# A change to a kernel

A Trainium2 kernel in Tile. Each change is traced through the code before it is run; then its result is given, and at the end why.

## The inputs

From the reference program:

~~~python
D_MODEL = 1024
BATCH = 1
SEQ = 256
DEPTH = 2
HEAD_DIM = 64
D_MIX = D_MODEL
D_FF = 2752
EPS = 1e-6
NEG_INF = -1e30
BLOCK = 128
CONV_CH = D_MODEL // 2
CONV_WIDTH = 31
SWA_Q_HEADS = (D_MIX - CONV_CH) // HEAD_DIM
SWA_KV_HEADS = 2
SWA_GROUP = SWA_Q_HEADS // SWA_KV_HEADS
SWA_WINDOW = 128
EVEN_IN = 2 * CONV_CH + (SWA_Q_HEADS + 2 * SWA_KV_HEADS) * HEAD_DIM
DIL_HEADS = 8
DIL_PAIRS = ((128, 1), (512, 4), (2048, 16))
POOL_CH = D_MIX - DIL_HEADS * HEAD_DIM
POOL_SIZES = (2, 4, 8, 16)
POOL_GROUP = POOL_CH // len(POOL_SIZES)
ODD_IN = 3 * DIL_HEADS * HEAD_DIM + POOL_CH
N_EVEN = (DEPTH + 1) // 2
N_ODD = DEPTH // 2
CTX_LEN = 256
GRID_W = 64
ROPE_THETA = 10000.0
NEG_INF_2 = -1e30
NA_HEADS = 8
NA_WIN_H = 8
NA_WIN_W = 16
DIFF_HEADS = 4
DIFF_QK_DIM = 64
DIFF_V_DIM = 128
DENSE_BLOCK = 128
SWA_Q_HEADS_2 = 16
SWA_KV_HEADS_2 = 4
SWA_BLOCK = 128
PEER_HEADS = 8
PEER_NKEYS = 128
PEER_EXPERTS = PEER_NKEYS * PEER_NKEYS
PEER_QDIM = 256
PEER_TOPK = 16
def setup_inputs(seed=0):
    out = dict(first_inputs(seed))
    for name, value in second_inputs(seed + 1).items():
        if name != "x":
            out[name + "_2"] = value
    return out
def setup_inputs(seed=0):
    import zlib
    import numpy as np
    out = dict(_drawn_inputs(seed))
    spreads = {}
    factors = {'ev_conv_b': 2.997,
     'ev_ln_b': 5.692,
     'ev_q_norm_g': 7.985,
     'ev_k_norm_g': 8.0,
     'ev_sinks': 8.0,
     'od_q_norm_g': 8.0,
     'od_k_norm_g': 8.0,
     'b_mod_2': 3.36,
     'norm1_g_2': 7.694,
     'norm2_g_2': 5.63,
     'na_rpb_2': 8.0,
     'diff_lambda_2': 6.382,
     'diff_subln_g_2': 7.201,
     'swa_sink_2': 8.0}
    for name, (base, spread) in spreads.items():
        noise = np.random.default_rng([zlib.crc32(name.encode()), seed]).standard_normal(out[name].shape)
        drawn = base * np.exp(spread * noise) if base else spread * noise
        out[name] = __import__('jax').numpy.asarray(drawn.astype(out[name].dtype))
    for name, factor in factors.items():
        out[name] = (out[name] * factor).astype(out[name].dtype)
    return out
~~~

## The kernel

This version passes the check below. Parts that the changes do not touch are left out, as marked.

~~~python
import numpy as np
import concourse.bass as bass
import concourse.tile as tile
from concourse import mybir
F = mybir.dt.float32
R = mybir.dt.float32r
I32 = mybir.dt.int32
U32 = mybir.dt.uint32
AF = mybir.ActivationFunctionType
OP = mybir.AluOpType
AX = mybir.AxisListType
PSUM = bass.MemoryType.PSUM
D, S, P, KD = 1024, 256, 128, 8
FF = 2752
FT = (FF + P - 1) // P
EPS = 1e-6
NEG = -1e30
BIG = 3e38
LAM0 = 0.8 - 0.6
NE = 16384
RING0, RING1 = 32, 64
BG = 0
def _pm(v):
    v = np.asarray(v)
    return np.moveaxis(v.reshape(-1, P), -1, 0)
def _mt(w):
    k, n = w.shape
    return w.reshape(k // P, P, n // P, P).transpose(1, 2, 0, 3).reshape(P, -1)
def _rt(w):
    k, n = w.shape
    return w.reshape(k // P, P, n).transpose(1, 0, 2).reshape(P, -1)
def _pair_cols(w, nh):
    k = w.shape[0]
    return w.reshape(k, 2, nh // 2, 64).transpose(0, 2, 1, 3).reshape(k, nh * 64)
def _gqa_cols(w):
    k = w.shape[0]
    return w.reshape(k, 2, 2, 4, 64).transpose(0, 1, 3, 2, 4).reshape(k, 1024)
VEC = {}
def _vecs(i):
    cols, at = [], 0
    def put(name, a):
        nonlocal at
        a = np.ascontiguousarray(a).reshape(P, -1)
        VEC[name] = (at, a.shape[1])
        at += a.shape[1]
        cols.append(a)
# ... lines 47 to 60 left out
    return np.concatenate(cols, axis=1)
CON = {}
def _consts():
    cols, at = [], 0
    def put(name, a):
        nonlocal at
        a = np.asarray(a, np.float32).reshape(P, -1)
        CON[name] = (at, a.shape[1])
        at += a.shape[1]
        cols.append(a)
# ... lines 71 to 78 left out
    t = np.arange(S)
    row, col = (t // 64).astype(np.float32), (t % 64).astype(np.float32)
    inv = np.float32(10000.0) ** (-np.arange(0, 32, 2, dtype=np.float32) / np.float32(32))
    ar, ac = row[:, None] * inv, col[:, None] * inv
    ang = np.concatenate([ar, ar, ac, ac], axis=-1).astype(np.float32)
    cos, sin = np.cos(ang), np.sin(ang)
    sign = np.where((np.arange(64) % 32) < 16, -1.0, 1.0)
    ct, st = cos.T, (sin * sign).T
    ct, st = np.concatenate([ct, ct]), np.concatenate([st, st])
    put("cos", ct)
    put("sin", st)
    put("cos8", ct * 0.125)
    put("sin8", st * 0.125)
    put("iota16", np.tile(np.arange(16), (P, 1)))
    put("iota", np.tile(p, (P, 1)))
    return np.concatenate(cols, axis=1)
MSK = ("ev", "odm", "odc", "win")
def _masks():
    d = np.arange(S)[:, None] - np.arange(S)[None, :]
    ev = np.where((d >= 0) & (d < 128), 0.0, NEG)
    c = (((d >= 0) & (d <= 128)) * 1.0 + ((d >= 0) & (d % 4 == 0)) + ((d >= 0) & (d % 16 == 0)))
    odm = np.where(c > 0, 0.0, NEG)
    win = np.where(np.abs(d) <= 128, 0.0, NEG)
    m = np.stack([ev, odm, c, win])
    m = m.reshape(4, 2, P, S).transpose(2, 0, 1, 3).reshape(P, -1)
    cnt = np.stack([1.0 / np.minimum(np.arange(1, S + 1), w) for w in (2, 4, 8, 16)])
    cnt = np.broadcast_to(cnt.reshape(1, -1), (P, 4 * S))
    return np.concatenate([m, cnt], axis=1).astype(np.float32)
def _na_bias(rpb):
    t = np.arange(S)
    r, c = t // 64, t % 64
    cs = np.clip(c - 8, 0, 48)
    dr = r[None, :] - r[:, None] + 7
    dc = c[None, :] - c[:, None] + 15
    ok = (c[None, :] >= cs[:, None]) & (c[None, :] < cs[:, None] + 16)
    b = np.where(ok[None], rpb[:, dr, np.clip(dc, 0, 30)], np.float32(NEG)).astype(rpb.dtype)
    return b.reshape(8, 2, P, S).transpose(2, 0, 1, 3).reshape(P, -1)
def prep(i):
    i = {k: np.asarray(v) for k, v in i.items()}
    a = {}
    a["vec"] = _vecs(i)
    a["con"] = _consts()
    a["msk"] = _masks()
    a["nab"] = _na_bias(i["na_rpb_2"][0])
    a["row"] = np.concatenate([i["ev_sinks"][0], i["swa_sink_2"][0], i["diff_lambda_2"][0].reshape(-1)])[None, :]
    a["xT"] = _rt(i["x"][0].T)
    a["cT"] = _rt(i["ctx_2"][0].T)
    g = i["ffn_w_gate"].reshape(4, KD, P, FF).transpose(0, 2, 1, 3)
    u = i["ffn_w_up"].reshape(4, KD, P, FF).transpose(0, 2, 1, 3)
    gu = np.stack([g, u], axis=2)
    n = FF // P * P
    body = gu[..., :n].reshape(4, P, 2, KD, n // P, P).transpose(0, 1, 4, 2, 3, 5).reshape(4, P, -1)
    tail = gu[..., n:].reshape(4, P, -1)
    a["gu"] = np.concatenate([body, tail], axis=2).reshape(4 * P, -1)
    a["dn"] = i["ffn_w_down"].reshape(4 * FF, D)
    w = i["ev_w_in"][0]
    a["evw"] = _mt(np.concatenate([w[:, :1024], _pair_cols(w[:, 1024:1536], 8), w[:, 1536:]], axis=1))
    w = i["ev_w_out"][0]
    a["evo"] = _mt(np.concatenate([w[:512], w[512:].reshape(2, 4, 64, D).transpose(1, 0, 2, 3).reshape(512, D)]))
    w = i["od_w_in"][0]
    a["odw"] = np.concatenate([_mt(w[:, :1024]), _rt(w[:, 1024:1536]), _mt(w[:, 1536:])], axis=1)
    a["odo"] = _mt(i["od_w_out"][0])
    a["plw"] = i["od_pool_w"][0].transpose(1, 0, 2).reshape(P, -1)
    w = i["w_in_even_2"][0]
    a["e2w"] = np.concatenate([_mt(w[:, :1024]), _rt(w[:, 1024:1536]), _mt(w[:, 1536:2560]), _rt(w[:, 2560:])], axis=1)
    a["e2o"] = _mt(i["w_out_even_2"][0])
    w = i["w_in_odd_2"][0]
    a["o2w"] = np.concatenate([_mt(_gqa_cols(w[:, :1024])), _mt(w[:, 1024:1280]), _rt(w[:, 1280:])], axis=1)
    a["o2o"] = _mt(_gqa_cols(i["w_out_odd_2"][0].T).T)
    a["wmod"] = np.concatenate([_mt(x) for x in i["w_mod_2"]])
    a["wq"] = np.concatenate([_mt(x) for x in i["peer_wq_2"]])
    k = i["peer_keys_2"]
    a["keys"] = k.reshape(2, 16, P, P).transpose(0, 3, 1, 2).reshape(2 * P, -1)
    a["pu"] = i["peer_u_2"][0]
    a["ut"] = i["peer_u_2"].reshape(2, P, P, KD, P).transpose(0, 4, 2, 3, 1).reshape(2 * P, -1)
    a["pv"] = i["peer_v_2"].reshape(2 * NE, D)
    return {n: np.ascontiguousarray(x) for n, x in a.items()}
class Chain:
    def __init__(self, name, ppool, ps):
        self.name, self.ppool, self.ps = name, ppool, ps
        self.cls = {}
    def use(self, pool, **bufs):
        for c, n in bufs.items():
            self.cls[c.strip("_")] = (pool, n)
        return self
class Kern:
    def __init__(self, tc, ap, out, dbg=None):
        self.tc, self.nc, self.ap, self.out, self.dbg = tc, tc.nc, ap, out, dbg or {}
        self.n = 0
    def nm(self, s):
        self.n += 1
        return f"{s}{self.n}"
    def tap(self, name, ap):
        if name in self.dbg:
            self.nc.sync.dma_start(self.dbg[name], ap)
    def const(self, shape, dt=F, name=None):
        return self.cpool.tile(shape, dt, name=name or self.nm("c"))
    def t(self, ch, cls, shape, dt=F):
        n = int(np.prod(shape[1:]))
        lim = {"8": 2048, "4": 1024, "2": 512, "1": 256, "u": 288, "s": 16, "r": 1024, "k": 1024, "g": 128, "H": 1024, "L": 1024, "a": 256}[cls]
        assert n <= lim, (cls, shape)
        pool, bufs = ch.cls[cls]
        tl = pool.tile([P, lim], dt, name=self.nm(ch.name + cls), tag=ch.name + cls, bufs=bufs)
        v = tl[:, :n]
        if len(shape) == 3:
            v = v.rearrange("p (a b) -> p a b", a=shape[1])
        elif len(shape) == 4:
            v = v.rearrange("p (a b c) -> p a b c", a=shape[1], b=shape[2])
        return v
    def t8(self, ch, dt=F):
        if "8" in ch.cls:
            v = self.t(ch, "8", [P, KD, S], dt)
            return [v[:, k, :] for k in range(KD)]
        v = [self.t(ch, "4", [P, 4, S], dt) for _ in range(2)]
        return [v[k // 4][:, k % 4, :] for k in range(KD)]
    def p(self, ch, n=512):
        tl = ch.ppool.tile([P, 512], F, name=self.nm(ch.name + "p"), tag=ch.name + "p", bufs=ch.ps)
        return tl[:, :n]
    def vec(self, name, i=0, n=1):
        at, _ = VEC[name]
        return self.vt[:, at + i:at + i + n]
    def con(self, name):
        at, n = CON[name]
        return self.ct[:, at:at + n]
    def wt(self, ch, src, rows=P):
        nc = self.nc
        n = src.shape[-1]
        raw = self.t(ch, "r", [P, 1024])
        L = self.t(ch, "L", [P, 1024], R)
        H = self.t(ch, "H", [P, 1024], R)
        f = raw[:rows, :n]
        nc.sync.dma_start(f, src)
        nc.scalar.copy(H[:rows, :n], f)
        nc.vector.tensor_tensor(out=L[:rows, :n], in0=f, in1=H[:rows, :n].bitcast(F), op=OP.subtract)
        return H, L
    def mm3(self, out, w, x, first=True, last=True, skip=False):
        (wh, wl), (xh, xl) = w, x
        mm = self.nc.tensor.matmul
        mm(out, wh, xh, start=first, stop=False, skip_group_check=skip)
        mm(out, wh, xl, start=False, stop=False, skip_group_check=skip)
        mm(out, wl, xh, start=False, stop=last, skip_group_check=skip)
    def split(self, src, H, L, eng=None):
        self.nc.scalar.copy(H, src)
        self.nc.vector.tensor_tensor(out=L, in0=src, in1=H.bitcast(F), op=OP.subtract)
    def mtiles(self, ch, w, ms, x, evac, col0=0, kd=KD):
        xH, xL = x
        ms = list(ms)
        for i in range(0, len(ms), 2):
            grp = ms[i:i + 2]
            ps = self.p(ch)
            for j, m in enumerate(grp):
                c = col0 + m * kd * P
                H, L = self.wt(ch, w[:, c:c + kd * P])
                o = ps[:, j * S:(j + 1) * S]
                for k in range(kd):
                    sl = slice(k * P, (k + 1) * P)
                    self.mm3(o, (H[:, sl], L[:, sl]), (xH[k], xL[k]), k == 0, k == kd - 1)
            for j, m in enumerate(grp):
                evac(m, ps[:, j * S:(j + 1) * S])
    def rtiles(self, ch, w, col0, n, x, evac):
        xH, xL = x
        per = 1024 // n
        pss = [self.p(ch) for _ in range(2)]
        for i in range(KD // per):
            c = col0 + i * 1024
            H, L = self.wt(ch, w[:, c:c + 1024])
            for tt in range(2):
                ts = slice(tt * P, (tt + 1) * P)
                for j in range(per):
                    k = i * per + j
                    sl = slice(j * n, (j + 1) * n)
                    o = pss[tt][:, :n]
                    mm = self.nc.tensor.matmul
                    mm(o, xH[k][:, ts], H[:, sl], start=k == 0, stop=False)
                    mm(o, xL[k][:, ts], H[:, sl], start=False, stop=False)
# ... lines 254 to 256 left out
    def rstd(self, ch, ps, scale):
        nc = self.nc
        n = ps.shape[-1]
        v, r, q = (self.t(ch, "1", [P, n]) for _ in range(3))
        nc.scalar.activation(r, ps, AF.Abs_reciprocal_sqrt, bias=self.eps, scale=scale)
        nc.scalar.activation(v, ps, AF.Identity, bias=self.eps, scale=scale)
        nc.scalar.activation(q, r, AF.Square)
        nc.vector.scalar_tensor_tensor(out=v, in0=v, scalar=-0.5, in1=q, op0=OP.mult, op1=OP.mult)
        nc.vector.scalar_tensor_tensor(out=r, in0=v, scalar=1.5, in1=r, op0=OP.add, op1=OP.mult)
        return r
    def sumsq(self, ch, srcs, w):
        ps = self.p(ch, S)
        for i, s in enumerate(srcs):
            q = self.t(ch, "1", [P, S])
            self.nc.scalar.activation(q, s, AF.Square)
            self.nc.tensor.matmul(ps, w, q, start=i == 0, stop=i == len(srcs) - 1)
        return ps
    def norm(self, ch, x, a, sh=None, keep=False):
        nc = self.nc
        r = self.rstd(ch, self.sumsq(ch, [x[:, k, :] for k in range(KD)], self.con("ones")), 1.0 / D)
        H, L = self.t8(ch, R), self.t8(ch, R)
        h = self.t8(ch) if keep else None
        for k in range(KD):
            t = h[k] if keep else self.t(ch, "1", [P, S])
            nc.vector.scalar_tensor_tensor(out=t, in0=x[:, k, :], scalar=a[:, k:k + 1], in1=r, op0=OP.mult, op1=OP.mult)
            if sh is not None:
                nc.scalar.activation(t, t, AF.Identity, bias=sh[:, k:k + 1])
            self.split(t, H[k], L[k])
        return (H, L, h) if keep else (H, L)
    def axpy(self, x, ps, s):
        self.nc.vector.scalar_tensor_tensor(out=x, in0=ps, scalar=s, in1=x, op0=OP.mult, op1=OP.add)
    def ffn(self, ch, x, fi, a):
# ... lines 289 to 293 left out
        def down(m, rows, gH, gL):
            H, L = self.wt(ch, dn[fi * FF + m * P:fi * FF + m * P + rows, :], rows)
            for j in range(KD):
                o = acc[j // 2][:, (j % 2) * S:(j % 2 + 1) * S]
                sl = slice(j * P, (j + 1) * P)
                self.mm3(o, (H[:rows, sl], L[:rows, sl]), (gH[:rows], gL[:rows]),
                         m == 0 and j % 2 == 0, m == FT - 1 and j % 2 == 1, skip=True)
        for m in range(FT):
            rows = min(P, FF - m * P)
            ps = self.p(ch)
            for g in range(2):
                c = m * 2 * KD * P + g * KD * rows
                H, L = self.wt(ch, gu[fi * P:(fi + 1) * P, c:c + KD * rows])
# ... lines 307 to 320 left out
        for j in range(KD):
            self.axpy(x[:, j, :], acc[j // 2][:, (j % 2) * S:(j % 2 + 1) * S], 0.5)
    def probs(self, ch, q, segs, sink=None, mult=None, causal=False, norm=True):
        nc = self.nc
        ns = len(segs)
# ... lines 326 to 378 left out
    def transP(self, ch, Pt, ns, causal=False):
# ... lines 380 to 389 left out
                    nc.tensor.transpose(ps[:, st * S + qt * P:st * S + (qt + 1) * P], Pt[:, qt, c:c + P], self.con("ident"))
# ... lines 391 to 398 left out
    def pv(self, out, pT, vs):
        n = len(pT)
        for i, ((pt, q0), v) in enumerate(zip(pT, vs)):
            self.nc.tensor.matmul(out[:, q0 * P:], v, pt[:, q0 * P:], start=i == 0, stop=i == n - 1)
    def heads(self, ch, specs, oH, oL, tile0):
        for j, pair in enumerate(specs):
            po = self.p(ch, S)
            for s, sp in enumerate(pair):
                Pt = self.probs(ch, sp["q"], sp["segs"], sp.get("sink"), sp.get("mult"), sp.get("causal", False))
                pT = self.transP(ch, Pt, len(sp["segs"]), sp.get("causal", False))
                self.pv(po[s * 64:(s + 1) * 64, :], pT, sp["vs"])
            self.split(po, oH[tile0 + j], oL[tile0 + j])
    def headnorm(self, ch, ps, g, scale=None):
        nc = self.nc
        r = self.rstd(ch, self.sumsq(ch, [ps], self.con("blk")), 1.0 / 64)
        return r
    def bcast_mask(self, ch, i, cls="2"):
        m = self.t(ch, cls, [P, 2, S])
        self.nc.sync.dma_start(m, self.ap["msk"][:, i * 512:(i + 1) * 512].rearrange("p (a b) -> p a b", a=2))
        return m
    def even1(self, ch, x, a):
        nc = self.nc
        W = self.ap["evw"]
        h = self.norm(ch, x, a)
        val, u = {}, {}
        def ev_val(m, ps):
            val[m] = self.t(ch, "1", [P, S])
            nc.scalar.copy(val[m], ps)
        def ev_gate(m, ps):
            g = self.t(ch, "1", [P, S])
            nc.scalar.activation(g, ps, AF.Sigmoid)
            u[m - 4] = self.t(ch, "u", [P, 30 + S])
            nc.gpsimd.memset(u[m - 4][:, :30], 0.0)
            nc.vector.tensor_tensor(out=u[m - 4][:, 30:], in0=val[m - 4], in1=g, op=OP.mult)
# ... lines 433 to 435 left out
        def hn(dst, key, g):
            def f(m, ps):
                r = self.headnorm(ch, ps, g)
                dst[m] = self.t(ch, "1", [P, S])
                nc.vector.scalar_tensor_tensor(out=dst[m], in0=ps, scalar=g, in1=r, op0=OP.mult, op1=OP.mult)
            return f
# ... lines 442 to 468 left out
        ps = self.p(ch, S)
        for c in range(4):
            nc.tensor.matmul(ps, self.con("ones"), cv[c], start=c == 0, stop=c == 3)
        mu = self.t(ch, "1", [P, S])
        nc.scalar.activation(mu, ps, AF.Copy, scale=1.0 / 512)
        for c in range(4):
            nc.vector.tensor_tensor(out=cv[c], in0=cv[c], in1=mu, op=OP.subtract)
        r = self.rstd(ch, self.sumsq(ch, cv, self.con("ones")), 1.0 / 512)
        for c in range(4):
            nc.vector.tensor_tensor(out=cv[c], in0=cv[c], in1=r, op=OP.mult)
            nc.scalar.activation(cv[c], cv[c], AF.Silu, bias=self.vec("ln_b", c), scale=self.vec("ln_g", c))
            self.split(cv[c], oH[c], oL[c])
        self.mtiles(ch, self.ap["evo"], range(8), (oH, oL), lambda m, ps: self.axpy(x[:, m, :], ps, 1.0))
    def odd1(self, ch, x, a):
        nc = self.nc
        W = self.ap["odw"]
        h = self.norm(ch, x, a)
        q, kk, u = {}, {}, {}
        def hn(dst, g):
            def f(m, ps):
                r = self.headnorm(ch, ps, g)
                dst[m] = self.t(ch, "1", [P, S])
                nc.vector.scalar_tensor_tensor(out=dst[m], in0=ps, scalar=g, in1=r, op0=OP.mult, op1=OP.mult)
            return f
        gq = self.t(ch, "s", [P, 1])
        nc.vector.tensor_scalar(gq, self.vec("od_q_norm_g"), 0.125, None, op0=OP.mult)
        self.mtiles(ch, W, range(0, 4), h, hn(q, gq))
        self.mtiles(ch, W, range(4, 8), h, hn(kk, self.vec("od_k_norm_g")))
        v = self.t(ch, "4", [P, 2, 512])
        self.rtiles(ch, W, 8192, 512, h, lambda tt, ps: nc.scalar.copy(v[:, tt, :], ps))
        def ev_u(m, ps):
            u[m] = self.t(ch, "1", [P, S])
            nc.scalar.copy(u[m], ps)
        self.mtiles(ch, W, range(4), h, ev_u, col0=12288)
        oH, oL = self.t8(ch, R), self.t8(ch, R)
        mask, mult = self.bcast_mask(ch, 1), self.bcast_mask(ch, 2)
        cnt = self.t(ch, "4", [P, 4, S])
        nc.sync.dma_start(cnt, self.ap["msk"][:, 2048:3072].rearrange("p (a b) -> p a b", a=4))
        specs = []
        for j in range(4):
            pair = []
            for s in range(2):
                b = slice(s * 64, (s + 1) * 64)
                hh = 2 * j + s
                pair.append(dict(q=q[j][b], segs=[(kk[4 + j][b], mask)], mult=mult, causal=True,
                                 vs=[v[:, t, hh * 64:(hh + 1) * 64] for t in range(2)]))
            specs.append(pair)
        self.heads(ch, specs, oH, oL, 0)
        plw = self.wt(ch, self.ap["plw"])
        for g in range(4):
# ... lines 519 to 521 left out
            while d < w:
                n = self.t(ch, "1", [P, S])
                nc.gpsimd.tensor_copy(n[:, :d], s[:, :d])
                nc.vector.tensor_tensor(out=n[:, d:], in0=s[:, d:], in1=s[:, :S - d], op=OP.add)
                s = n
                d *= 2
            nc.vector.tensor_tensor(out=s, in0=s, in1=cnt[:, g, :], op=OP.mult)
            nc.vector.tensor_tensor(out=s, in0=s, in1=u[g], op=OP.subtract)
            pH, pL = self.t(ch, "1", [P, S], R), self.t(ch, "1", [P, S], R)
            self.split(s, pH, pL)
            ps = self.p(ch, S)
            sl = slice(g * P, (g + 1) * P)
            self.mm3(ps, (plw[0][:, sl], plw[1][:, sl]), (pH, pL))
            t = self.t(ch, "1", [P, S])
            nc.vector.tensor_scalar(t, ps, self.vec("pool_scale", g), None, op0=OP.mult)
            self.split(t, oH[4 + g], oL[4 + g])
        self.mtiles(ch, self.ap["odo"], range(8), (oH, oL), lambda m, ps: self.axpy(x[:, m, :], ps, 1.0))
    def modsetup(self):
        self.sc = self.const([P, KD, 2])
        self.nc.scalar.activation(self.sc.rearrange("p a b -> p (a b)"), self.vec("c", 0, 16), AF.Silu)
        self.mod = [(self.const([P, 2, 6, KD]), self.const([P, 2, 2, KD])) for _ in range(2)]
    def modulation(self, ch, l):
        nc = self.nc
        mod, ga = self.mod[l]
        ps = self.p(ch)
        for m in range(48):
            raw = self.t(ch, "r", [P, 1024])
            nc.sync.dma_start(raw, self.ap["wmod"][l * P:(l + 1) * P, m * 1024:(m + 1) * 1024])
            for k in range(KD):
                nc.tensor.matmul(ps[:, 2 * m:2 * m + 2], raw[:, k * P:(k + 1) * P], self.sc[:, k, :], start=k == 0,
                                 stop=k == KD - 1)
        for t in range(2):
            nc.vector.tensor_tensor(out=mod[:, t].rearrange("p a b -> p (a b)"),
                                    in0=ps[:, :96].rearrange("p (m t) -> p t m", t=2)[:, t, :],
                                    in1=self.vec("b_mod", l * 48, 48), op=OP.add)
            for i, (nm, c) in enumerate((("norm1", 1), ("norm2", 4))):
                nc.vector.scalar_tensor_tensor(out=ga[:, t, i], in0=mod[:, t, c], scalar=1.0,
                                               in1=self.vec(nm, l * KD, KD), op0=OP.add, op1=OP.mult)
    def rope(self, ch, ps, cos, sin):
        nc = self.nc
        t0 = self.t(ch, "1", [P, S])
        nc.scalar.copy(t0, ps)
        p2 = self.p(ch, S)
        nc.tensor.matmul(p2, self.con("perm"), t0, start=True, stop=True)
        b = self.t(ch, "1", [P, S])
        nc.vector.tensor_tensor(out=b, in0=p2, in1=self.con(sin), op=OP.mult)
        nc.vector.tensor_tensor(out=t0, in0=t0, in1=self.con(cos), op=OP.mult)
        o = self.t(ch, "1", [P, S])
        nc.vector.tensor_tensor(out=o, in0=t0, in1=b, op=OP.add)
        return o
    def e2_proj(self, ch, h, rope):
        nc = self.nc
        W = self.ap["e2w"]
        d = {}
        kv = None if rope else [self.t(ch, "k", [P, 4, S]) for _ in range(2)]
        def cp(key, scale, dst=None):
            def f(m, ps):
                o = self.t(ch, "1", [P, S]) if dst is None else dst[:, m % 4, :]
                nc.scalar.activation(o, ps, AF.Copy, scale=scale)
                d[key, m % 4] = o
            return f
        def rp(key, c, s):
            def f(m, ps):
                d[key, m % 4] = self.rope(ch, ps, c, s)
            return f
        va, vb = (self.t(ch, "4" if rope else "k", [P, 2, 512]) for _ in range(2))
        self.mtiles(ch, W, range(0, 4), h, cp("qa", 0.125))
        self.mtiles(ch, W, range(4, 8), h, cp("ka", 1.0, kv and kv[0]))
        self.rtiles(ch, W, 8192, 512, h, lambda tt, ps: nc.scalar.copy(va[:, tt, :], ps))
        self.mtiles(ch, W, range(0, 4), h, rp("qb", "cos8", "sin8") if rope else cp("qb", 0.125), col0=12288)
        self.mtiles(ch, W, range(4, 8), h, rp("kb", "cos", "sin") if rope else cp("kb", 1.0, kv[1]),
                    col0=12288)
        self.rtiles(ch, W, 20480, 512, h, lambda tt, ps: nc.scalar.copy(vb[:, tt, :], ps))
        d["va"], d["vb"] = va, vb
        return d
    def e2_attn(self, ch, d, c, x, gate):
# ... lines 598 to 600 left out
        for j in range(4):
            pair = []
            if c:
                nb = self.t(ch, "4", [P, 2, 2, S])
                nc.sync.dma_start(nb, self.ap["nab"][:, j * 1024:(j + 1) * 1024].rearrange("p (h a b) -> p h a b", h=2, a=2))
            for s in range(2):
                b = slice(s * 64, (s + 1) * 64)
                hh = 2 * j + s
                hs = slice(hh * 64, (hh + 1) * 64)
                segs = [(c["ka", j][b], None)] if c else []
                segs.append((d["ka", j][b], nb[:, s] if c else None))
# ... lines 612 to 614 left out
        for j in range(4):
            E, r = [], []
            for s in range(2):
                b = slice(s * 64, (s + 1) * 64)
                segs = ([(c["kb", j][b], None)] if c else []) + [(d["kb", j][b], None)]
                e, rr = self.probs2(ch, d["qb", j][b], segs)
# ... lines 621 to 629 left out
            pT = self.transP(ch, E[0], ns)
            vsl = slice(j * P, (j + 1) * P)
            vs = ([c["vb"][:, t, vsl] for t in range(2)] if c else []) + [d["vb"][:, t, vsl] for t in range(2)]
            po = self.p(ch, S)
            self.pv(po, pT, vs)
            rr = self.rstd(ch, self.sumsq(ch, [po], self.con("ones")), 1.0 / P)
            t = self.t(ch, "1", [P, S])
            nc.vector.scalar_tensor_tensor(out=t, in0=po, scalar=self.subg, in1=rr, op0=OP.mult, op1=OP.mult)
            self.split(t, oH[4 + j], oL[4 + j])
        self.mtiles(ch, self.ap["e2o"], range(8), (oH, oL), lambda m, ps: self.axpy(x[:, m, :], ps, gate[:, m:m + 1]))
    def probs2(self, ch, q, segs):
        nc = self.nc
        ns = len(segs)
        E = self.t(ch, "2" if ns == 1 else "4", [P, 2, ns * S])
        nm = self.t(ch, "s", [P, 2])
        l = self.t(ch, "s", [P, 2])
        for qt in range(2):
            ps = self.p(ch, ns * S)
            for i, (k, _) in enumerate(segs):
                nc.tensor.matmul(ps[:, i * S:(i + 1) * S], q[:, qt * P:(qt + 1) * P], k, start=True, stop=True)
            b = nm[:, qt:qt + 1]
            nc.vector.tensor_reduce(out=b, in_=ps, axis=AX.X, op=OP.max, negate=True)
            nc.scalar.activation(E[:, qt], ps, AF.Exp, bias=b, accum_out=l[:, qt:qt + 1])
        r = self.t(ch, "s", [P, 2])
        nc.vector.reciprocal(r, l)
        return E, r
    def o2(self, ch, x, hx, hc, gate):
        nc = self.nc
        W = self.ap["o2w"]
        q, kx, kc = {}, {}, {}
        self.mtiles(ch, W, range(8, 10), hc, lambda m, ps: (kc.__setitem__(m - 8, self.t(ch, "1", [P, S])),
                                                          nc.scalar.copy(kc[m - 8], ps)))
        vx = self.t(ch, "2", [P, 2, S])
        vc = self.t(ch, "2", [P, 2, S])
        self.rtiles(ch, W, 10240, S, hc, lambda tt, ps: nc.scalar.copy(vc[:, tt, :], ps))
        self.mtiles(ch, W, range(8, 10), hx, lambda m, ps: kx.__setitem__(m - 8, self.rope(ch, ps, "cos", "sin")))
        self.rtiles(ch, W, 10240, S, hx, lambda tt, ps: nc.scalar.copy(vx[:, tt, :], ps))
        self.mtiles(ch, W, range(0, 8), hx, lambda m, ps: q.__setitem__(m, self.rope(ch, ps, "cos8", "sin8")))
        oH, oL = self.t8(ch, R), self.t8(ch, R)
        mask = self.bcast_mask(ch, 3)
        for j in range(8):
            a = j // 4
            pair = []
            for s in range(2):
                kv = 2 * a + s
                hh = kv * 4 + j % 4
                b = slice(s * 64, (s + 1) * 64)
                ks = slice(kv * 64, (kv + 1) * 64)
                pair.append(dict(q=q[j][b], segs=[(kx[a][b], mask), (kc[a][b], None)], sink=self.nsink[:, 8 + hh:9 + hh],
                                 vs=[vx[:, t, ks] for t in range(2)] + [vc[:, t, ks] for t in range(2)]))
            self.heads(ch, [pair], oH, oL, j)
        self.mtiles(ch, self.ap["o2o"], range(8), (oH, oL), lambda m, ps: self.axpy(x[:, m, :], ps, gate[:, m:m + 1]))
    def route(self, ch, h, layer):
        nc = self.nc
        keys = self.ap["keys"][layer * P:(layer + 1) * P, :]
        W = self.ap["wq"][layer * P:(layer + 1) * P, :]
        sv = [self.t(ch, "1", [P, 16, 16]) for _ in range(2)]
        si = [self.t(ch, "1", [P, 16, 16], U32) for _ in range(2)]
        def top(vals, m8, i8, n=P):
            nc.vector.max(out=m8[:, 0:8], in_=vals)
            nc.vector.max_index(out=i8[:, 0:8], in_max=m8[:, 0:8], in_values=vals)
            nc.vector.match_replace(out=vals, in_to_replace=m8[:, 0:8], in_values=vals, imm_value=-BIG)
            nc.vector.max(out=m8[:, 8:16], in_=vals)
            nc.vector.max_index(out=i8[:, 8:16], in_max=m8[:, 8:16], in_values=vals)
        def ev(m, ps):
            qT = self.t(ch, "1", [P, S])
            nc.scalar.copy(qT, ps)
            ky = self.t(ch, "1", [P, P])
            nc.sync.dma_start(ky, keys[:, m * P:(m + 1) * P])
            pp = self.p(ch, S)
            for tt in range(2):
                nc.tensor.matmul(pp[:, tt * P:(tt + 1) * P], qT[:, tt * P:(tt + 1) * P], ky, start=True, stop=True)
            sc = self.t(ch, "1", [P, 2, P])
            nc.scalar.copy(sc.rearrange("p a b -> p (a b)"), pp)
            for tt in range(2):
                top(sc[:, tt], sv[tt][:, m], si[tt][:, m])
        self.mtiles(ch, W, range(16), h, ev)
        res = []
        io = self.con("iota16")[:, None, :].to_broadcast([P, 16, 16])
        for tt in range(2):
            sif = self.t(ch, "1", [P, 16, 16])
            nc.vector.tensor_copy(sif, si[tt])
            fv = self.t(ch, "1", [P, 8, 16])
            fi = self.t(ch, "1", [P, 8, 16], U32)
            for h2 in range(8):
                cand = self.t(ch, "1", [P, 16, 16])
                nc.vector.tensor_tensor(out=cand, in0=sv[tt][:, 2 * h2, :, None].to_broadcast([P, 16, 16]),
                                        in1=sv[tt][:, 2 * h2 + 1, None, :].to_broadcast([P, 16, 16]), op=OP.add)
                top(cand.rearrange("p a b -> p (a b)"), fv[:, h2], fi[:, h2])
            idx = []
            for side in range(2):
# ... lines 721 to 728 left out
                for h2 in range(8):
                    oh = self.t(ch, "1", [P, 16, 16])
                    nc.vector.tensor_tensor(out=oh, in0=pf[:, h2, :, None].to_broadcast([P, 16, 16]), in1=io, op=OP.is_equal)
                    nc.vector.tensor_tensor(out=oh, in0=oh, in1=sif[:, 2 * h2 + side, None, :].to_broadcast([P, 16, 16]),
                                            op=OP.mult)
                    nc.vector.tensor_reduce(out=out[:, h2], in_=oh, axis=AX.X, op=OP.add)
                idx.append(out)
            g = self.t(ch, "1", [P, 8, 16])
            nc.vector.tensor_tensor(out=g, in0=fv, in1=fv[:, :, 0:1].to_broadcast([P, 8, 16]), op=OP.subtract)
            nc.scalar.activation(g, g, AF.Exp)
            z = self.t(ch, "s", [P, 8])
            nc.vector.tensor_reduce(out=z, in_=g, axis=AX.X, op=OP.add)
            nc.vector.reciprocal(z, z)
            nc.vector.tensor_tensor(out=g, in0=g, in1=z[:, :, None].to_broadcast([P, 8, 16]), op=OP.mult)
            res.append((idx[0], idx[1], g))
        return res
    def peer_dense(self, ch, x, layer, a, sh, gate, ring):
# ... lines 746 to 748 left out
        gd = self.gd
        iota = self.con("iota")
        for tt in range(2):
            pt = self.p(ch, 3 * P)
            for j in range(3):
                nc.tensor.transpose(pt[:, j * P:(j + 1) * P], res[tt][j].rearrange("p a b -> p (a b)"), self.con("ident"))
            tr = self.t(ch, "2", [P, 3, P])
            nc.scalar.copy(tr.rearrange("p a b -> p (a b)"), pt)
            for c in range(8):
                st = self.t(ch, "8", [P, P, 16])
                for q in range(4):
                    t0 = c * 16 + q * 4
                    A = self.t(ch, "2", [P, 4, P])
                    nc.vector.tensor_tensor(out=A, in0=tr[:, 0, t0:t0 + 4, None].to_broadcast([P, 4, P]),
                                            in1=iota[:, None, :].to_broadcast([P, 4, P]), op=OP.is_equal)
                    B = self.t(ch, "2", [P, 4, P])
                    ps = self.p(ch)
                    for t in range(4):
                        nc.vector.tensor_scalar(B[:, t, :], iota, tr[:, 1, t0 + t:t0 + t + 1], tr[:, 2, t0 + t:t0 + t + 1],
                                                op0=OP.is_equal, op1=OP.mult)
                        nc.tensor.matmul(ps[:, t * P:(t + 1) * P], A[:, t, :], B[:, t, :], start=True, stop=True)
                    nc.scalar.copy(st[:, :, q * 4:(q + 1) * 4].rearrange("p e t -> p t e"),
                                   ps.rearrange("p (t e) -> p t e", t=4))
                k = tt * 8 + c
# ... lines 773 to 776 left out
        G = None
        acc = None
        for e in range(P + ring):
            if e < P:
                H, L = self.wt(ch, ut[:, e * 1024:(e + 1) * 1024])
# ... lines 782 to 792 left out
            if v % 8 == 0:
                G = self.t(ch, "8", [P, 16, 8, 16])
# ... lines 795 to 802 left out
            H, L = self.wt(ch, pv[:, v, :])
            for j in range(KD):
                sl = slice(j * P, (j + 1) * P)
                self.mm3(acc[j // 2][:, (j % 2) * S:(j % 2 + 1) * S], (H[:, sl], L[:, sl]), (wH, wL),
                         v == 0 and j % 2 == 0, v == P - 1 and j % 2 == 1, skip=True)
        for j in range(KD):
            self.axpy(x[:, j, :], acc[j // 2][:, (j % 2) * S:(j % 2 + 1) * S], gate[:, j:j + 1])
    def peer_gather(self, ch, x, layer, a, sh, gate):
        nc = self.nc
        H, L, h32 = self.norm(ch, x, a, sh, keep=True)
        res = self.route(ch, (H, L), layer)
        pu, pv = self.ap["pu"], self.ap["pv"]
        for tt in range(2):
            hr = self.t(ch, "4", [P, 1024])
            for half in range(2):
                ps = self.p(ch)
                for k in range(4):
                    nc.tensor.transpose(ps[:, k * P:(k + 1) * P], h32[half * 4 + k][:, tt * P:(tt + 1) * P], self.con("ident"))
                nc.scalar.copy(hr[:, half * 512:(half + 1) * 512], ps)
            i1, i2, g = res[tt]
            ef = self.t(ch, "g", [P, P])
            nc.vector.scalar_tensor_tensor(out=ef, in0=i1.rearrange("p a b -> p (a b)"), scalar=128.0,
                                           in1=i2.rearrange("p a b -> p (a b)"), op0=OP.mult, op1=OP.add)
            idx = self.t(ch, "g", [P, P], I32)
            assert layer == 0
            nc.vector.tensor_copy(idx, ef)
            act = self.t(ch, "g", [P, P])
            for k in range(P):
                r = self.t(ch, "4", [P, 1024])
                nc.gpsimd.indirect_dma_start(out=r, out_offset=None, in_=pu,
                                             in_offset=bass.IndirectOffsetOnAxis(ap=idx[:, k:k + 1], axis=0))
                nc.vector.tensor_tensor_reduce(out=r, in0=r, in1=hr, scale=1.0, scalar=0.0, op0=OP.mult, op1=OP.add,
                                               accum_out=act[:, k:k + 1])
            w = self.t(ch, "g", [P, P])
# ... lines 837 to 839 left out
            for k in range(P):
                r = self.t(ch, "4", [P, 1024])
                nc.gpsimd.indirect_dma_start(out=r, out_offset=None, in_=pv,
                                             in_offset=bass.IndirectOffsetOnAxis(ap=idx[:, k:k + 1], axis=0))
                if k == 0:
                    nc.vector.tensor_scalar(acc, r, w[:, 0:1], None, op0=OP.mult)
                else:
                    nc.vector.scalar_tensor_tensor(out=acc, in0=r, scalar=w[:, k:k + 1], in1=acc, op0=OP.mult, op1=OP.add)
            for half in range(2):
                ps = self.p(ch)
                for k in range(4):
                    kk = half * 4 + k
                    nc.tensor.transpose(ps[:, k * P:(k + 1) * P], acc[:, kk * P:(kk + 1) * P], self.con("ident"))
                for k in range(4):
                    kk = half * 4 + k
                    self.axpy(x[:, kk, tt * P:(tt + 1) * P], ps[:, k * P:(k + 1) * P], gate[:, kk:kk + 1])
    def build(self):
        tc, nc, ap = self.tc, self.nc, self.ap
        from contextlib import ExitStack, contextmanager
        st = self.stages
        @contextmanager
        def late(off):
            p0 = tc.cur_priority
            tc.cur_priority = p0 + off
            yield
            tc.cur_priority = p0
        with ExitStack() as es:
            ec = es.enter_context
            sb = lambda n, e=ec: e(tc.tile_pool(name=n, bufs=1))
            self.cpool = sb("const")
            pp = ec(tc.tile_pool(name="ps", bufs=1, space=PSUM))
            dr = ec(tc.tile_pool(name="dram", bufs=1, space=bass.MemoryType.DRAM))
            self.gd = dr.tile([P, 16, 2048], F, name="gd")
            M = Chain("m", pp, 6).use(sb("w"), r=3, H=2, L=2)
            B = Chain("b", pp, 2)
            self.eps = self.const([P, 1], name="eps")
            nc.vector.memset(self.eps, EPS)
            nv, ncn = ap["vec"].shape[1], ap["con"].shape[1]
            self.vt = self.const([P, nv], name="vec")
            self.ct = self.const([P, ncn], name="con")
            nc.sync.dma_start(self.vt, ap["vec"])
            nc.sync.dma_start(self.ct, ap["con"])
            x = self.const([P, KD, S], name="x")
            cx = self.const([P, KD, S], name="cx")
            nc.sync.dma_start(x, ap["xT"].rearrange("p (a b) -> p a b", a=KD))
            nc.scalar.dma_start(cx, ap["cT"].rearrange("p (a b) -> p a b", a=KD))
            row = self.const([P, 280], name="row")
            nc.scalar.dma_start(row, bass.AP(tensor=ap["row"].tensor, offset=ap["row"].offset, ap=[[0, P], [1, 280]]))
            self.nsink = self.const([P, 24], name="nsink")
            nc.vector.tensor_scalar(self.nsink, row[:, :24], -1.0, None, op0=OP.mult)
            e = self.const([P, 2], name="lame")
            scr = self.const([P, 64], name="lams")
            for i in range(2):
                nc.vector.tensor_tensor_reduce(out=scr, in0=row[:, 24 + 128 * i:88 + 128 * i],
                                               in1=row[:, 88 + 128 * i:152 + 128 * i], scale=1.0, scalar=0.0,
                                               op0=OP.mult, op1=OP.add, accum_out=e[:, i:i + 1])
            nc.scalar.activation(e, e, AF.Exp)
            self.lam = self.const([P, 1], name="lam")
            nc.vector.tensor_scalar(self.lam, e[:, 0:1], e[:, 1:2], LAM0, op0=OP.subtract, op1=OP.add)
            self.subg = self.const([P, 1], name="subg")
            nc.vector.tensor_scalar(self.subg, self.vec("subln"), 1.0 - LAM0, None, op0=OP.mult)
            self.modsetup()
            ng = lambda l, i: self.vec("norm_g", (l * 3 + i) * KD, KD)
            md = lambda l, t, c: self.mod[l][0][:, t, c]
            ga = lambda l, t, i: self.mod[l][1][:, t, i]
            gat = ExitStack()
            B.use(sb("gat", gat.enter_context), _4=7, g=8, s=12)
            bkv = ExitStack()
            B.use(sb("bkv", bkv.enter_context), k=4)
            with ExitStack() as ph:
                e2 = ph.enter_context
                B.use(sb("bA", e2), _2=4, _1=14, r=2, H=1, L=1)
                M.use(sb("mA", e2), _8=2, _4=2, _2=6, _1=22, u=4, s=12)
                with late(BG):
                    if "mod" in st:
                        self.modulation(B, 0)
                    if "ctx0" in st:
                        hc = self.norm(B, cx, ga(0, 1, 0), md(0, 1, 0))
                        dc = self.e2_proj(B, hc, False)
                        self.e2_attn(B, dc, None, cx, md(0, 1, 2))
                        self.tap("c_attn", cx)
                    if "ctx0p" in st:
                        self.peer_gather(B, cx, 0, ga(0, 1, 1), md(0, 1, 3), md(0, 1, 5))
                        self.tap("c_peer", cx)
                if "ffn0" in st:
                    self.ffn(M, x, 0, ng(0, 0))
                    self.tap("x_ffn0", x)
                if "even1" in st:
                    self.even1(M, x, ng(0, 1))
                    self.tap("x_even1", x)
                if "ffn1" in st:
                    self.ffn(M, x, 1, ng(0, 2))
                    self.ffn(M, x, 2, ng(1, 0))
                    self.tap("x_ffn2", x)
                if "odd1" in st:
                    self.odd1(M, x, ng(1, 1))
                    self.tap("x_odd1", x)
                if "ffn3" in st:
                    self.ffn(M, x, 3, ng(1, 2))
                    self.tap("x_ffn3", x)
            with ExitStack() as ph:
                M.use(sb("mA2", ph.enter_context), _8=3, _4=6, _2=6, _1=30, s=12)
                if "x0" in st:
                    hx = self.norm(M, x, ga(0, 0, 0), md(0, 0, 0))
                    dx = self.e2_proj(M, hx, True)
                    self.e2_attn(M, dx, dc, x, md(0, 0, 2))
                    self.tap("x_attn0", x)
            bkv.close()
            with ExitStack() as ph:
                M.use(sb("mB", ph.enter_context), _8=6, _2=6, _1=24, s=12, a=RING0 + 1)
                with late(BG):
                    if "mod" in st:
                        self.modulation(M, 1)
                if "x0p" in st:
                    self.peer_dense(M, x, 0, ga(0, 0, 1), md(0, 0, 3), md(0, 0, 5), RING0)
                    self.tap("x_peer0", x)
            gat.close()
            with ExitStack() as ph:
                M.use(sb("mC", ph.enter_context), _8=4, _4=6, _2=8, _1=28, s=12)
                if "x1" in st:
                    hc = self.norm(M, cx, ga(1, 1, 0), md(1, 1, 0))
                    hx = self.norm(M, x, ga(1, 0, 0), md(1, 0, 0))
                    self.o2(M, x, hx, hc, md(1, 0, 2))
                    self.tap("x_attn1", x)
            with ExitStack() as ph:
                M.use(sb("mD", ph.enter_context), _8=6, _2=6, _1=24, s=12, a=RING1 + 1)
                if "x1p" in st:
                    self.peer_dense(M, x, 1, ga(1, 0, 1), md(1, 0, 3), md(1, 0, 5), RING1)
                    self.tap("x_peer1", x)
                r = self.rstd(M, self.sumsq(M, [x[:, k, :] for k in range(KD)], self.con("ones")), 1.0 / D)
                for k in range(KD):
                    o = self.t(M, "1", [P, S])
                    nc.vector.scalar_tensor_tensor(out=o, in0=x[:, k, :], scalar=self.vec("final", k), in1=r, op0=OP.mult,
                                                   op1=OP.mult)
                    nc.sync.dma_start(self.out[:, k * S:(k + 1) * S], o)
ALL = ("ffn0", "even1", "ffn1", "odd1", "ffn3", "mod", "ctx0", "x0", "ctx0p", "x0p", "x1", "x1p")
def kernel(**inputs):
# ... lines 977 to 980 left out
    ap = {n: nc.dram_tensor("in_" + n, a.shape, mybir.dt.from_np(a.dtype), kind="ExternalInput").ap() for n, a in arrays.items()}
    out = nc.dram_tensor("out", (P, KD * S), F, kind="ExternalOutput").ap()
    with tile.TileContext(nc) as tc:
        k = Kern(tc, ap, out)
        k.stages = ALL
        k.build()
    r = _run(nc, [{"in_" + n: a for n, a in arrays.items()}], core_ids=[0])
    y = r.results[0]["out"]
    return np.ascontiguousarray(y.reshape(P, KD, S).transpose(2, 1, 0).reshape(1, S, D))
~~~

## The check

Each version is built for the chip and then run in the instruction-level simulator with its race detector on. The run must end, and the outputs must be finite and agree with the reference within bounds. A version can fail by a data race, a semaphore race, a deadlock, NaN or inf, wrong values, a read of memory that it has not written, or a refusal by the build. The simulator fills memory that was never written with NaN and refuses most reads of bytes that still belong to an earlier tile. Tile gives a tile its slot at its first write; tiles of one tag take their slots in the order in which the code first writes them, while other ready work may be reordered; a deadlock over slots is found when the kernel is built. The race detector takes semaphore waits and drains, with what follows from them, as order. Queue order serves between TensorE's matmuls and transposes, except in the row-tile case below; on another engine it does not order a compute instruction's write after an earlier compute instruction's read, whatever the distance. It also counts as data races, when nothing orders them, two engines on one PSUM bank and 32-partition quadrant, reads included; two matmuls from different row tiles of one tiling mode into one bank and quadrant; and two Pool instructions in which different Q7 cores both read or both write the same 16 partitions, the cores being counted from each operand's start partition. A wait on an engine's compute instruction covers its earlier compute instructions. Most reads of SBUF or PSUM bytes last written under another tensor's name are refused, padding included.

## Change 1, to the kernel above

~~~diff
--- before.py
+++ after.py
@@ -145,7 +145,7 @@
     w = i["w_in_odd_2"][0]
     a["o2w"] = np.concatenate([_mt(_gqa_cols(w[:, :1024])), _mt(w[:, 1024:1280]), _rt(w[:, 1280:])], axis=1)
     a["o2o"] = _mt(_gqa_cols(i["w_out_odd_2"][0].T).T)
-    a["wmod"] = np.concatenate([_mt(x) for x in i["w_mod_2"]])
+    a["wmod"] = i["w_mod_2"].reshape(2 * D, 6 * D)
     a["wq"] = np.concatenate([_mt(x) for x in i["peer_wq_2"]])
     k = i["peer_keys_2"]
     a["keys"] = k.reshape(2, 16, P, P).transpose(0, 3, 1, 2).reshape(2 * P, -1)
@@ -154,8 +154,8 @@
     a["pv"] = i["peer_v_2"].reshape(2 * NE, D)
     return {n: np.ascontiguousarray(x) for n, x in a.items()}
 class Chain:
-    def __init__(self, name, ppool, ps):
-        self.name, self.ppool, self.ps = name, ppool, ps
+    def __init__(self, name, ppool, ps, dma):
+        self.name, self.ppool, self.ps, self.dma = name, ppool, ps, dma
         self.cls = {}
     def use(self, pool, **bufs):
         for c, n in bufs.items():
@@ -207,7 +207,7 @@
         L = self.t(ch, "L", [P, 1024], R)
         H = self.t(ch, "H", [P, 1024], R)
         f = raw[:rows, :n]
-        nc.sync.dma_start(f, src)
+        ch.dma.dma_start(f, src)
         nc.scalar.copy(H[:rows, :n], f)
         nc.vector.tensor_tensor(out=L[:rows, :n], in0=f, in1=H[:rows, :n].bitcast(F), op=OP.subtract)
         return H, L
@@ -543,16 +543,29 @@
     def modulation(self, ch, l):
         nc = self.nc
         mod, ga = self.mod[l]
-        ps = self.p(ch)
-        for m in range(48):
-            raw = self.t(ch, "r", [P, 1024])
-            nc.sync.dma_start(raw, self.ap["wmod"][l * P:(l + 1) * P, m * 1024:(m + 1) * 1024])
+        pt = self.p(ch, 96)
+        for r in range(3):
+            ps = self.p(ch)
             for k in range(KD):
-                nc.tensor.matmul(ps[:, 2 * m:2 * m + 2], raw[:, k * P:(k + 1) * P], self.sc[:, k, :], start=k == 0,
-                                 stop=k == KD - 1)
+                for h in range(2):
+                    raw = self.t(ch, "r", [P, 1024])
+                    row = l * D + k * P
+                    ch.dma.dma_start(raw, self.ap["wmod"][row:row + P, r * 2048 + h * 1024:r * 2048 + (h + 1) * 1024])
+                    for j in range(2):
+                        q = (2 * h + j) * 32
+                        nc.tensor.matmul(ps[q:q + 2, :], self.sc[:, k, :], raw[:, j * 512:(j + 1) * 512], start=k == 0,
+                                         stop=k == KD - 1, skip_group_check=True)
+            sb = self.t(ch, "2", [P, 512])
+            for j in range(4):
+                nc.scalar.copy(sb[32 * j:32 * j + 2, :], ps[32 * j:32 * j + 2, :])
+            for j in range(4):
+                for i in range(4):
+                    m = r * 16 + j * 4 + i
+                    q = slice(32 * j, 32 * j + 2)
+                    nc.tensor.transpose(pt[:, 2 * m:2 * m + 2], sb[q, i * P:(i + 1) * P], self.con("ident")[q, q])
         for t in range(2):
             nc.vector.tensor_tensor(out=mod[:, t].rearrange("p a b -> p (a b)"),
-                                    in0=ps[:, :96].rearrange("p (m t) -> p t m", t=2)[:, t, :],
+                                    in0=pt.rearrange("p (m t) -> p t m", t=2)[:, t, :],
                                     in1=self.vec("b_mod", l * 48, 48), op=OP.add)
             for i, (nm, c) in enumerate((("norm1", 1), ("norm2", 4))):
                 nc.vector.scalar_tensor_tensor(out=ga[:, t, i], in0=mod[:, t, c], scalar=1.0,
@@ -695,7 +708,7 @@
             qT = self.t(ch, "1", [P, S])
             nc.scalar.copy(qT, ps)
             ky = self.t(ch, "1", [P, P])
-            nc.sync.dma_start(ky, keys[:, m * P:(m + 1) * P])
+            ch.dma.dma_start(ky, keys[:, m * P:(m + 1) * P])
             pp = self.p(ch, S)
             for tt in range(2):
                 nc.tensor.matmul(pp[:, tt * P:(tt + 1) * P], qT[:, tt * P:(tt + 1) * P], ky, start=True, stop=True)
@@ -870,8 +883,8 @@
             pp = ec(tc.tile_pool(name="ps", bufs=1, space=PSUM))
             dr = ec(tc.tile_pool(name="dram", bufs=1, space=bass.MemoryType.DRAM))
             self.gd = dr.tile([P, 16, 2048], F, name="gd")
-            M = Chain("m", pp, 6).use(sb("w"), r=3, H=2, L=2)
-            B = Chain("b", pp, 2)
+            M = Chain("m", pp, 6, nc.sync).use(sb("w"), r=3, H=2, L=2)
+            B = Chain("b", pp, 2, nc.gpsimd)
             self.eps = self.const([P, 1], name="eps")
             nc.vector.memset(self.eps, EPS)
             nv, ncn = ap["vec"].shape[1], ap["con"].shape[1]
@@ -913,6 +926,7 @@
                 with late(BG):
                     if "mod" in st:
                         self.modulation(B, 0)
+                        self.modulation(B, 1)
                     if "ctx0" in st:
                         hc = self.norm(B, cx, ga(0, 1, 0), md(0, 1, 0))
                         dc = self.e2_proj(B, hc, False)
@@ -947,9 +961,6 @@
             bkv.close()
             with ExitStack() as ph:
                 M.use(sb("mB", ph.enter_context), _8=6, _2=6, _1=24, s=12, a=RING0 + 1)
-                with late(BG):
-                    if "mod" in st:
-                        self.modulation(M, 1)
                 if "x0p" in st:
                     self.peer_dense(M, x, 0, ga(0, 0, 1), md(0, 0, 3), md(0, 0, 5), RING0)
                     self.tap("x_peer0", x)
~~~

### Trace

1. The hunks, in order.
- `prep`: `wmod` becomes the plain matrix `[2*D, 6*D]` = [2048, 6144].
- `Chain.__init__`: a new field `dma`.
- `wt`: the load into tag `r` is issued by `ch.dma`.
- `modulation`: a new PSUM tile `pt` (96 columns), one `ps` tile per `r`, tag `bp`, 2 slots. `self.sc` becomes the stationary operand. Outputs go to partitions 0, 32, 64, 96. A new SBUF tile `sb` has tag `b2`. 48 transposes write `pt`. The final add reads `pt`.
- `route`: the `ky` load is issued by `ch.dma`.
- `build`: M gets `nc.sync`, B gets `nc.gpsimd`.
- `build`: `self.modulation(B, 1)` follows `self.modulation(B, 0)`.
- `build`: `self.modulation(M, 1)` is removed from phase `mB`.

2. Host layout and loads. The old loop covered 48 tiles of 128 columns, so each layer is [1024, 6144] and the reshape holds. `row = l * D + k * P` gives rows 0..127 for l=0, k=0 and rows 1920..2047 for l=1, k=7. Columns: r=0, h=0 gives 0..1023; r=1, h=1 gives 3072..4095; r=2, h=1 gives 5120..6143. Every load is in bounds, fp32 to fp32, with 4 KiB contiguous rows.

3. Do the values land where the final add expects them? The matmul computes `lhsT.T @ rhs` with `self.sc[:, k, :]` as [128, 2] and `raw[:, j*512:(j+1)*512]` as [128, 512], giving [2, 512]. `q = (2 * h + j) * 32` takes 0, 32, 64, 96. Block b = 2h+j holds weight columns r*2048 + b*512 onward. The transpose uses `m = r * 16 + j * 4 + i`, so m*128 = r*2048 + j*512 + i*128. For r=1, j=2, i=3: m=27, and 27*128 = 3456 = 2048+1024+384. For the last, m=47 writes `pt[:, 94:96]`. Column 2m+t of `pt` is what the old `ps[:, 2m+t]` held, so the arithmetic matches.

4. Do the four accumulation groups in one `ps` bank disturb each other? At k=0 four matmuls carry `start=True`, at partitions 0, 32, 64, 96. The Trainium skill, "PSUM — Partial Sum Buffer", states that a first matmul clears the written-bits of the bank only on the quadrants it writes, and that groups in different quadrants of one bank are independent. Each output names 2 partitions of its own quadrant. Trips k=1..7 add into the same partitions and columns. All these matmuls contract over partitions 0..127, so they are column tiles of one row position, and TensorE queue order serves. The sums come out whole.

5. Is unwritten memory read? `nc.scalar.copy(sb[32 * j:32 * j + 2, :], ps[32 * j:32 * j + 2, :])` reads partitions 0-1, 32-33, 64-65, 96-97, exactly those written in step 4. The transposes read `sb[q, i * P:(i + 1) * P]` on the same partitions, columns 0..511, written under the name of this `sb`. `pt` is the view `tl[:, :96]`, and m = 0..47 fills all 96 columns on 128 partitions before the add. `sb` has 512 elements against `"2": 512`, and B holds `_2=4`. ScalarE may read PSUM and starts on quadrant boundaries. `put("ident", ...)` is left out; the 2×2 diagonal block of an identity is an identity. Nothing unwritten is touched.

6. Do two PSUM slots suffice? `pt` takes its slot at its first write, not at `self.p(ch, 96)`. First writes: `ps` r=0 takes slot A. The first transpose gives `pt` slot B; it needs only the copies out of `ps` r=0. After those four copies slot A is released. `ps` r=1 and r=2 reuse A in turn while `pt` holds B. `pt` is released after the two adds, which depend only on the transposes, `vt` and `mod`. Layer 1 starts its `ps` in A and its `pt` in B once released. At most two tiles are live, so no cycle forms. Tag `br` (2 slots) releases each `raw` after two matmuls.

7. Which row tile does each transpose use? The operands are `sb[q, ...]` and `self.con("ident")[q, q]` with `q = slice(32 * j, 32 * j + 2)`. The Trainium skill, "TensorE: Matmul & The Clock Gate", states that a transpose is a matmul, that the row of the tile position comes from where the operands start in SBUF, and that matmuls in distinct row groups run concurrently. By hand, r=0:
- j=0, m=0..3: start partition 0, `pt[:, 0:8]`.
- j=1, m=4..7: start partition 32, `pt[:, 8:16]`.
- j=2, m=8..11: start partition 64, `pt[:, 16:24]`.
- j=3, m=12..15: start partition 96, `pt[:, 24:32]`.
Each contracts over 2 partitions and writes 128 partitions, so all share one tiling mode. All write the single bank of `pt`, on all four quadrants. That is four row tiles into one bank and quadrant.

8. What orders m=3 (row 0) before m=4 (row 32)? They are neighbours in the code. m=4 waits on the ScalarE copy for j=1, which reads `ps` and follows from the accumulation matmuls, not from transpose m=3. The columns 6:8 and 8:10 are disjoint, so no data dependency joins them. Tile gives two TensorE writes in one PSUM tile queue order only. The check accepts queue order between TensorE instructions except across row tiles of one tiling mode, and counts such a pair into one bank and quadrant as a race. If the scheduler places `ps` r=1 matmuls between them, those of k=0 wait on DMAs and on the release of slot A, neither of which follows from a transpose's completion. The same page on PSUM leaves synchronisation between row tiles to software, and the code adds none. The pair is unordered already at l=0, r=0, and again at j=1→2 and j=2→3.

9. Does the build stop earlier? Start partitions 0/32/64/96 match the tile positions that the TensorE page lists for rows and for columns. The outputs are fp32, 4-byte aligned, within one bank. `skip_group_check=True` covers the interleaved groups. No tag grows, so space is unchanged. The printed lines show no refusal; the transposes between groups of another bank open no group in `ps`.

10. The remaining hunks. B's loads in `wt` and `route` now go through the GpSimd queue: plain copies of [128, ≤1024] without transpose, legal there, with Tile's semaphores on each `raw` and `ky`. Their Pool neighbours are the indirect gathers, which wait on `idx`; order among them affects timing. `self.mod[1]` lives in the const pool and is now written earlier, before `ga(1, ...)` and `md(1, ...)` are read in phases `mC` and `mD`; Tile tracks those reads by tile. The removed `modulation(M, 1)` takes with it only waits on its own `mr` and `mp` tiles. The heads of `ffn` and `peer_dense` are left out.

11. Weighing. Layout, accumulation, slots and coverage all close in steps 2 to 6. The fault of steps 7 and 8 is present in the first `modulation` call. A build refusal of the small-tile transposes or of the operands at partition 96 is possible but not shown by any printed line. The forecast is a data race between transposes of different row tiles into the bank of `pt`.

Verdict before the run: it fails with a data race (chance of passing: 10 in 100).

### Result

The version failed with a data race.

~~~text
PsumBankConflict: PSUM bank conflict (core 0): PE WRITE(bp6_108) and the earlier PE WRITE(bp6_108) both use PSUM bank 1, partitions 0-31, and nothing orders them: the earlier instruction is PE instruction #189 and engine PE is only synchronized with PE instructions through #179. PSUM collision: two Tensor Engine matmuls from different row tiles (stationary operands at SBUF partitions 0 and 32, tiling mode 32x128) write the same PSUM bank quadrant (partitions 0-127 and 0-127) without ordering. The PE array runs different row tiles of one tiling mode concurrently; on trn2 this is NRT error 1004 (PSUM_COLLISION) at 4 or more fp32 columns per matmul and silently wrong sums at 1-2 columns.
Prior Instruction I-182 :  PE Matmult out=[dt.float32@bp6_108_set+6:[[512, 128], [1, 2]]] in=[dt.float32@con_70_set:[[1680, 2], [1, 2]], dt.float32@b224_174_set+384:[[512, 2], [1, 128]]] start_tensor_calc=True stop_tensor_calc=True is_transpose=True tile_size=(32, 128) tile_position=(0, 0) 
Current Instruction I-183 :  PE Matmult wait:S[Activation_49]>=42 out=[dt.float32@bp6_108_set+8:[[512, 128], [1, 2]]] in=[dt.float32@con_70_set+53792:[[1680, 2], [1, 2]], dt.float32@b224_174_set+16384:[[512, 2], [1, 128]]] start_tensor_calc=True stop_tensor_calc=True is_transpose=True tile_size=(32, 128) tile_position=(32, 0) 
~~~

## Trying a fix

Steps 7 and 8 found this fault. The message's I-182 and I-183 are m=3 (`bp6_108` offset 6, row tile 0) and m=4 (offset 8, row tile 32). Its wait, Activation 42, covers a copy. The repair needs one row position for every write to `pt`.

~~~diff
--- before.py
+++ after.py
@@ -557,4 +557,5 @@
                                          stop=k == KD - 1, skip_group_check=True)
             sb = self.t(ch, "2", [P, 512])
+            nc.vector.memset(sb, 0.0)
             for j in range(4):
                 nc.scalar.copy(sb[32 * j:32 * j + 2, :], ps[32 * j:32 * j + 2, :])
@@ -563,5 +564,6 @@
                     m = r * 16 + j * 4 + i
                     q = slice(32 * j, 32 * j + 2)
-                    nc.tensor.transpose(pt[:, 2 * m:2 * m + 2], sb[q, i * P:(i + 1) * P], self.con("ident")[q, q])
+                    nc.tensor.matmul(pt[:, 2 * m:2 * m + 2], sb[:, i * P:(i + 1) * P], self.con("ident")[:, q], start=True,
+                                     stop=True)
         for t in range(2):
             nc.vector.tensor_tensor(out=mod[:, t].rearrange("p a b -> p (a b)"),
~~~

Each write to `pt` now contracts over partitions 0 to 127, so all share one row position and queue order serves. Identity columns 32j and 32j+1 select the same two rows. The `memset` keeps NaN out of the other 120 partitions, and Tile orders it before the copies. Tile counts are unchanged. The remaining risks are fp32 rounding in ordinary matmuls and a fault later in the run that the first one hid. Chance of passing: 85 in 100.

The patched version passed the check.

The pass confirms that the reshaped `wmod` rows reach the right columns of `pt` and that no later fault was hidden; it was not run on a chip. The patch cures the fault: no second row tile writes `pt`. One row position is one repair, not the only one, as the try had it: a wait between writes of different row tiles would order them too. It gives up the 2-partition transposes for full contractions and adds one `memset` per round. The GpSimd loads and the earlier `modulation(B, 1)` passed with it, though no run tested them alone.

## Why change 1 failed

Row tiles of one tiling mode may not write one PSUM bank and quadrant together, and software must order them; the message and the Trainium skill, "PSUM — Partial Sum Buffer", say so. Both give silently wrong sums at 1-2 columns, so on a chip these 2-column writes could go wrong with no error raised. Before the change, `raw[:, k * P:(k + 1) * P]` and `self.sc[:, k, :]` kept every write in one row position, with operands that start at partition 0.

The trace in hindsight. Steps 7 and 8 decided it: they named the pair and the lone ScalarE wait between its two halves. Step 10 lists the Pool neighbours of B's loads too narrowly: `nc.gpsimd.memset` in `even1` and `nc.gpsimd.tensor_copy` in `odd1` run on that engine in the same phase, which did not bear on the result. The result settles the doubt of steps 9 and 11: the build accepted the small transposes and the operands at partition 96. Step 5 rested on the left-out `ident` lines, as the patch does, and step 10 on left-out heads of `ffn` and `peer_dense`. The failing run stopped before the values of step 3 could show; the patched version keeps the column mapping, the accumulation of step 4, the PSUM tiles and the GpSimd loads, and it passed.

To carry over. When a change gives matmuls or transposes operands sliced at SBUF partitions 0, 32, 64 or 96, list each one's row tile and output bank and quadrant: between different row tiles of one tiling mode that write one bank and quadrant, even on disjoint columns, queue order does not serve, so a wait or an explicit drain must order them unless the row tile, the tiling mode, the bank or the quadrant is changed.
